# A change to a kernel

A Trainium2 kernel in raw Bass. Each change is traced through the code before it is run; then its result is given, and at the end why.

## The inputs

From the reference program:

~~~python
D_MODEL = 1024
BATCH = 1
SEQ = 256
DEPTH = 1
HEAD_DIM = 64
N_MOBA_HEADS = 6
N_DIFF_HEADS = 6
N_SB_HEADS = 6
DIFF_QK_DIM = HEAD_DIM // 2
MOBA_BLOCK = 256
MOBA_TOPK = 3
MOBA_Q_CHUNK = 64
Q_BLOCK = 128
D_FF = 2816
N_BRANCH = 3
LN_EPS = 1e-5
SUBLN_EPS = 1e-5
MOBA_W = N_MOBA_HEADS * HEAD_DIM
DIFF_QK_W = N_DIFF_HEADS * 2 * DIFF_QK_DIM
DIFF_V_W = N_DIFF_HEADS * HEAD_DIM
SB_W = N_SB_HEADS * HEAD_DIM
IN_SIZES = (MOBA_W, MOBA_W, MOBA_W, DIFF_QK_W, DIFF_QK_W, DIFF_V_W, SB_W, SB_W, SB_W, N_BRANCH * D_MODEL)
N_IN = 3 * MOBA_W + 2 * DIFF_QK_W + DIFF_V_W + 3 * SB_W + N_BRANCH * D_MODEL
F32 = jnp.float32
DEPTH_2 = 2
N_A_LAYERS = DEPTH_2 // 2
N_B_LAYERS = DEPTH_2 - N_A_LAYERS
CONV_WIDTH = 3
N_HEADS = 16
HEAD_DIM_2 = D_MODEL // N_HEADS
N_KV_GROUPS = 4
HEADS_PER_GROUP = N_HEADS // N_KV_GROUPS
CMP_BLOCK = 32
CMP_STRIDE = 16
CMP_HIDDEN = 4 * HEAD_DIM_2
SEL_BLOCK = 64
N_SELECT = 16
WINDOW = 512
N_KV_SLOTS = 6
QUERY_CHUNK = 32
EPS = 1e-6
def setup_inputs(seed=0):
    out = dict(first_inputs(seed))
    for name, value in second_inputs(seed + 1).items():
        if name != "x":
            out[name + "_2"] = value
    return out
def setup_inputs(seed=0):
    import zlib
    import numpy as np
    out = dict(_drawn_inputs(seed))
    spreads = {}
    factors = {'b_gate': 8.0,
     'diff_lambda': 3.325,
     'diff_subln_g': 8.0,
     'ffn_norm_2': 3.505,
     'kv_norm_2': 8.0,
     'cmp_pos_2': 2.876,
     'cmp_b1_2': 41.066,
     'k_norm_2': 8.0,
     'q_norm_2': 8.0}
    for name, (base, spread) in spreads.items():
        noise = np.random.default_rng([zlib.crc32(name.encode()), seed]).standard_normal(out[name].shape)
        drawn = base * np.exp(spread * noise) if base else spread * noise
        out[name] = __import__('jax').numpy.asarray(drawn.astype(out[name].dtype))
    for name, factor in factors.items():
        out[name] = (out[name] * factor).astype(out[name].dtype)
    return out
~~~

## The kernel

This version passes the check below. Parts that the changes do not touch are left out, as marked.

~~~python
from contextlib import ExitStack
import concourse.bass as bass
from concourse import mybir
F32 = mybir.dt.float32
F32R = mybir.dt.float32r
BF16 = mybir.dt.bfloat16
ALU = mybir.AluOpType
ACT = mybir.ActivationFunctionType
AX = mybir.AxisListType
P = 128
D = 1024
KC = D // P
S = 256
# ... lines 14 to 21 left out
HD = 64
# ... lines 23 to 33 left out
GROUPS = 4
PER_GROUP = 4
# ... lines 36 to 46 left out
def two_block_kernel(nc, t, out):
# ... lines 48 to 51 left out
    with ExitStack() as ctx:
# ... lines 53 to 62 left out
        x_sb = sb("x_sb", [P, NT, D])
# ... lines 64 to 66 left out
        gain = sb("gain", [P, 3, D])
# ... lines 68 to 79 left out
        bank = [ctx.enter_context(nc.psum_tensor(f"bank{i}", [P, 512], F32)) for i in range(8)]
# ... lines 81 to 84 left out
        X_PLACES = [(0, 0, bank[4]), (1, 0, bank[5]), (0, 1, bank[6]), (1, 1, bank[7])]
        MERGED_FIRST = [(0, 0, bank[6]), (1, 0, bank[7]), (0, 1, bank[0]), (1, 1, bank[1])]
        qk, v_mix, _, oT_hi, oT_lo, gates, b_gate, prob, probT, far, tmp, o_norm = layer_memory([
# ... lines 88 to 130 left out
        _, hT_hi, hT_lo, silu, h = layer_memory([
# ... lines 132 to 134 left out
        conv_v, conv_a, conv_c, conv_y, _, yT_hi, yT_lo, conv_b = layer_memory([
# ... lines 136 to 142 left out
        slab_used = sem("slab_used")
        loaded_x = [[sem(f"loaded_x{i}_{half}") for half in range(2)] for i in range(NT)]
# ... lines 145 to 150 left out
        last_half = sem("last_half")
        out_half = sem("out_half")
# ... lines 153 to 273 left out
        stored = sem("stored")
# ... lines 275 to 284 left out
        last = len(phases) - 1
        def has_ln(n):
            return n in ln_row
# ... lines 288 to 303 left out
        def normed_at(n, tt, which=None):
# ... lines 305 to 310 left out
        QKV = {"q, k of moba": ([(0, 256), (256, 256)], 4, 0), "k of moba, q of diff": ([(512, 256), (1152, 256)], 4, 4),
# ... lines 312 to 315 left out
        TILES = [("v of moba, sb",), ("v of diff",), ("q, k of moba",), ("k of moba, q of diff",), ("q, k of diff",),
# ... lines 317 to 390 left out
        def _(sp):
            def load(k, pieces):
                slot = k % SLOTS
                if k >= SLOTS:
                    sp.wait_ge(slab_used, k - SLOTS + 1)
                for dst, src in pieces(slot):
                    sp.dma_start(dst, src).then_inc(arrived[slot], 32 // len(pieces(slot)))
# ... lines 398 to 410 left out
            def gain_row(row, src, n_before):
                sp.dma_start(gain[:, row, :], src.partition_broadcast(P)).then_inc(gain_loaded[row], 16)
            def gains(n):
                if n > 0:
                    sp.wait_ge(normed, normed_before(n))
# ... lines 416 to 420 left out
            def x_part(tt, half):
                at = slice(half * 512, (half + 1) * 512)
                sp.dma_start(x_sb[:, tt, at], t["x"][0, tt * P:(tt + 1) * P, at]).then_inc(loaded_x[tt][half], 16)
            def opening_part(kh, chunks, done):
                dst = raw[:, kh, :].rearrange("p (k n) -> p k n", k=4)
                for at, w in ((0, ffn_weights(0)[0]), (256, ffn_weights(0)[1])):
                    sp.dma_start(dst[:, chunks, at:at + 256], half_rows(w, kh)[:, chunks, 0:256]).then_inc(done, 16)
# ... lines 428 to 435 left out
            for n, kind in enumerate(phases):
                s0 = first_slab[n]
                if kind == FFN:
# ... lines 439 to 450 left out
                    if n == 0:
                        for at, src in ((CONV_W, t["conv_w_2"][0].rearrange("w (k p) -> (w k) p", p=P)),
                                        (POS, t["cmp_pos_2"].rearrange("a (c q) d -> (a c) (q d)", q=2)),
                                        (CMP_B, t["cmp_b1_2"].rearrange("a (b p) -> (a b) p", p=P))):
                            sp.dma_start(z_sb[at:at + src.shape[0], 0, 0:P], src).then_inc(loaded_rows, 16)
                        for at, src in ((Q_NORM, t["q_norm_2"]), (K_NORM, t["k_norm_2"]), (SUBLN, t["diff_subln_g"])):
                            for twice in range(2):
                                sp.dma_start(z_sb[at:at + src.shape[0], 0, twice * HD:(twice + 1) * HD], src).then_inc(loaded_rows, 16)
                        sp.dma_start(z_sb[:, 1, 0:P], t["diff_lambda"][0].rearrange("a d -> (a d)").partition_broadcast(P)).then_inc(loaded_lam, 16)
# ... lines 460 to 465 left out
                elif kind == MIXER:
                    w = t["w_in"][0]
                    for d, (tile, kh) in enumerate(MIX_SLABS):
                        what = TILES[tile]
                        if d == ROUND[0].stop:
                            gains(n)
                            sp.wait_ge(normed, normed_before(n))
                            sp.dma_start(b_gate[:], t["b_gate"][0].partition_broadcast(P)).then_inc(loaded_mix, 16)
                        if what[0] == "gate":
                            c0 = GATE0 + what[1] * D + what[2] * 512
                            load(s0 + d, columns(w, kh, [(c0, 256), (c0 + 256, 256)]))
                        elif what[0] == "branch":
# ... lines 478 to 483 left out
                        else:
                            spans = QKV[what[0]][0]
                            load(s0 + d, columns(w, kh, spans, sum(c for _, c in spans)))
                    for d in range(KC // 2):
                        load(s0 + 32 + d, rows(t["w_out"][0], 2 * d))
                elif kind == CONV:
# ... lines 490 to 493 left out
                    for j in range(4):
                        for kh in range(2):
                            load(s0 + 4 + 2 * j + kh, columns(w, kh, [(D + 256 * j, 256), (2 * D + 256 * j, 256)]))
# ... lines 497 to 499 left out
                elif kind == KV:
# ... lines 501 to 504 left out
                    for kv in range(2):
                        for part in range(2):
                            src = t["cmp_w1_2"][kv, part * 1024:(part + 1) * 1024, :].rearrange("(k p) n -> p k n", p=P)
# ... lines 508 to 510 left out
                            load(s0 + 6 + 2 * kv + part, pieces)
                        if kv == 0:
                            for a in range(2):
                                sp.dma_start(cmp_w2[:, a, :, :], t["cmp_w2_2"][a].rearrange("(b p) d -> p b d", p=P)).then_inc(loaded_kv, 16)
                elif kind == NSA:
                    w = t["nsa_w_qg_2"][0]
                    for j in range(2):
                        for kh in range(2):
                            load(s0 + 2 * j + kh, columns(w, kh, [(512 * j, 256), (512 * j + 256, 256)]))
                    sp.wait_ge(normed, normed_before(n))
                    sp.dma_start(wg[:], w[:, D:D + 3 * NQ].rearrange("(k p) n -> p k n", p=P)).then_inc(loaded_wg, 16)
                    gains(n)
                    for d in range(KC // 2):
                        load(s0 + 4 + d, rows(t["nsa_w_o_2"][0], 2 * d))
            sp.wait_ge(summed, summed_before(last) + 1)
# ... lines 526 to 534 stand in the diff
            pool.wait_ge(pool_step, 1)
            pool.affine_select(out=ident[:], in_=ident[:], compare_op=ALU.not_equal, fill=1.0, base=0,
                               pattern=[[-1, P]], channel_multiplier=1).then_inc(pool_step, 1)
            pool.wait_ge(pool_step, 2)
            pool.tensor_copy(ident_b[:], ident[:]).then_inc(consts, 1)
            pool.memset(minus_half[:], -0.5).then_inc(pool_step, 1)
            pool.wait_ge(pool_step, 3)
            made = [3]
            def step(ins):
                made[0] += 1
                ins.then_inc(pool_step, 1)
                pool.wait_ge(pool_step, made[0])
# ... lines 547 to 557 left out
            for n, kind in enumerate(phases):
# ... lines 559 to 590 left out
                for tt in range(NT):
                    if has_ln(n):
# ... lines 593 to 600 left out
        def _(act):
# ... lines 602 to 617 left out
            def norm(n, tiles=range(NT)):
                if has_rms(n):
                    for tt in tiles:
                        for half in range(2):
                            if phases[n] == KV:
                                act.wait_ge(summed, summed_before(n))
                            elif half == 0:
                                act.wait_ge(row_half, rows_before[n] + tt + 1)
                            elif has_ln(n):
# ... lines 627 to 630 left out
                            nc.scalar.activation(z_sb[:, tt, at], x_sb[:, tt, at], ACT.Square,
                                                 accum_out=stats[:, total:total + 1]).then_inc(squared, 1)
            def boundary(n):
                split_to(first_slab[n + 1] + 5 - tail(n))
                if n < last:
                    for tt in range(NT):
# ... lines 637 to 640 left out
                        if tt == 0 and has_ln(n):
# ... lines 642 to 659 left out
            for n, kind in enumerate(phases):
                s0 = first_slab[n]
                if kind == MIXER:
                    def tile_out(tile):
                        what = TILES[tile]
                        if what[0] in QKV:
                            _, blocks, first = QKV[what[0]]
                            act.wait_ge(slab_used, s0 + MIX_SLABS.index((tile, 1)) + 1)
# ... lines 668 to 721 left out
                    def pair_out(p, src):
                        b = p // BC
                        if b > 0:
                            act.wait_ge(slab_used, s0 + branch_slab(b - 1, 1) + 1)
# ... lines 726 to 744 left out
                    def tiles(i, leave):
# ... lines 746 to 802 left out
                if kind == CONV:
                    split_to(s0 + 4)
                    for half in range(2):
                        act.wait_ge(slab_used, s0 + 2 * half + 2)
# ... lines 807 to 810 left out
                    for j in range(4):
                        k = s0 + 4 + 2 * j
                        split_to(k + LEAD)
                        act.wait_ge(slab_used, k + 2)
# ... lines 815 to 822 left out
                if kind == KV:
# ... lines 824 to 831 left out
                    def keys_out(slot, used):
                        v = (v_sel, v_win)[slot]
                        act.wait_ge(slab_used, s0 + used)
# ... lines 835 to 840 left out
                    act.wait_ge(slab_used, s0 + 5)
# ... lines 842 to 850 left out
                    def hidden_out(kv):
                        act.wait_ge(slab_used, s0 + 8 + 2 * kv)
# ... lines 853 to 868 left out
                if kind == NSA:
                    act.wait_ge(loaded_wg, 16)
                    nc.scalar.activation(wg_hi[:], wg[:], ACT.Copy).then_inc(wg_high, 1)
                    def squares(j, tt):
                        if tt == 0:
                            act.wait_ge(queries_psum, j + 1)
                        else:
                            act.wait_ge(slab_used, s0 + 2 * j + 2)
# ... lines 877 to 924 left out
                if kind == FFN:
# ... lines 926 to 931 left out
                    def feature_tile(j):
                        before, done = FT * f + j, joined_before[n] + j - token_tiles(n)
                        split_to(s0 + 2 * j + LEAD)
                        act.wait_ge(slab_used, s0 + 2 * j + 2)
# ... lines 936 to 946 left out
                    def tile(j):
# ... lines 948 to 953 left out
                        act.wait_ge(slab_used, s0 + 2 * j + 2)
# ... lines 955 to 972 left out
        def _(dve):
            steps = [0]
            def step(ins):
                steps[0] += 1
                ins.then_inc(dve_step, 1)
                dve.wait_ge(dve_step, steps[0])
            def split(k):
# ... lines 980 to 983 left out
                nc.vector.tensor_tensor(w_lo[:, slot, 0:width], raw[:, slot, 0:width],
                                        w_hi[:, slot, 0:width].bitcast(F32), ALU.subtract).then_inc(low_ready, 1)
# ... lines 986 to 990 left out
            def evacuate_input(index, order=TOKENS_FIRST, first=0):
                for place, (tt, q, src) in enumerate(order, first):
                    dve.wait_ge(xT_high, 4 * index + place + 1)
                    nc.vector.tensor_tensor(xT_lo[:, 4 * q:4 * q + 4, tt * P:(tt + 1) * P],
                                            src[:].rearrange("p (k m) -> p k m", k=4),
                                            xT_hi[:, 4 * q:4 * q + 4, tt * P:(tt + 1) * P].bitcast(F32),
                                            ALU.subtract).then_inc(xT_ready, 1)
            def add_output(n, tt, factor, y_at):
                if tt == 0:
# ... lines 1000 to 1011 stand in the diff
                        ins = nc.vector.scalar_tensor_tensor(out=part, in0=y, scalar=factor, in1=part,
                                                             op0=ALU.mult, op1=ALU.add)
                        if half == 0 and has_rms(n):
                            ins.then_inc(row_half, 1)
                        if tt == 1 and n == last and half == 0:
                            ins.then_inc(out_half, 1)
                ins.then_inc(summed, 1)
            def layer_norm(n, tt, factor):
                dve.wait_ge(summed, summed_before(n) + tt + 1)
                for half in range(2):
                    ins = nc.vector.bn_stats(bn[:, tt, half, :], x_sb[:, tt, half * 512:(half + 1) * 512])
                step(ins)
                step(nc.vector.bn_aggr(stats[:, 4 * tt:4 * tt + 2], bn[:, tt, :, :]))
                nc.vector.tensor_scalar(stats[:, 4 * tt + 2:4 * tt + 3], stats[:, 4 * tt + 1:4 * tt + 2], LN_EPS / factor ** 2, None,
                                        ALU.add).then_inc(spread, 1)
            def layer_norm_apply(n, tt):
# ... lines 1028 to 1035 stand in the diff
                    at = slice(half * 512, (half + 1) * 512)
                    nc.vector.scalar_tensor_tensor(out=x_sb[:, tt, at], in0=x_sb[:, tt, at], scalar=rstd, in1=gain[:, 1, at],
                                                   op0=ALU.mult, op1=ALU.add).then_inc(done, 1)
            def rms_norm(n, tt):
                mean = stats[:, 10 + 2 * tt:11 + 2 * tt]
                for half in range(2):
                    dve.wait_ge(squared, 2 * (NT * rms_uses[n] + tt) + half + 1)
                    if half == 0:
                        step(nc.vector.tensor_scalar(mean, stats[:, 8 + tt:9 + tt], 1.0 / D, RMS_EPS, ALU.mult, ALU.add))
                    else:
                        nc.vector.scalar_tensor_tensor(out=mean, in0=stats[:, 14 + tt:15 + tt], scalar=1.0 / D, in1=mean,
                                                       op0=ALU.mult, op1=ALU.add).then_inc(spread, 1)
                dve.wait_ge(rstd_ready, normed_at(n, tt, RMS))
                dve.wait_ge(gain_loaded[2], 16 * (rms_uses[n] + 1))
                for half, done in enumerate((input_half, normed)):
                    at = slice(half * 512, (half + 1) * 512)
                    nc.vector.scalar_tensor_tensor(out=z_sb[:, tt, at], in0=x_sb[:, tt, at], scalar=stats[:, 11 + 2 * tt:12 + 2 * tt],
                                                   in1=gain[:, 2, at], op0=ALU.mult, op1=ALU.mult).then_inc(done, 1)
            def boundary(n, factor, y_at):
                split_to(first_slab[n + 1] + (2 if has_ln(n) and not has_rms(n) else 1))
                for tt in range(NT):
                    add_output(n, tt, factor, y_at)
                    if has_ln(n):
                        layer_norm(n, tt, factor)
# ... lines 1060 to 1062 left out
                    if tt == 1 and not (has_ln(n) and has_rms(n)):
                        split_to(first_slab[n + 1] + (3 if has_ln(n) else 2))
                    if n < last:
# ... lines 1066 to 1069 left out
            def first_part(at, ready, done):
                dve.wait_ge(ready, 1)
                nc.vector.tensor_tensor(w_lo[:, 0, at], raw[:, 0, at], w_hi[:, 0, at].bitcast(F32), ALU.subtract).then_inc(done, 1)
# ... lines 1073 to 1082 left out
            def small_parameters():
# ... lines 1084 to 1087 left out
                nc.vector.tensor_reduce(lam_col[:, 0:2], dots, AX.X, ALU.add).then_inc(lam_dots, 1)
                dve.wait_ge(lam_exp, 1)
                step(nc.vector.tensor_tensor(lam_col[:, 4:5], lam_col[:, 3:4], lam_col[:, 2:3], ALU.subtract))
                step(nc.vector.tensor_scalar(lam_col[:, 5:6], lam_col[:, 4:5], -LAMBDA_INIT, None, ALU.add))
                step(nc.vector.tensor_scalar(lam_col[:, 6:7], cols[:, SUBLN:SUBLN + 1], 1.0 - LAMBDA_INIT, None, ALU.mult))
            minus_lam, out_gain = lam_col[:, 5:6], lam_col[:, 6:7]
            for n, kind in enumerate(phases):
                s0 = first_slab[n]
                if kind == MIXER:
                    def tile_out(tile):
                        what, src = TILES[tile], pair_of(tile)
                        if what[0] in QKV and QKV[what[0]][1] == 0:
                            dve.wait_ge(slab_used, s0 + MIX_SLABS.index((tile, 1)) + 1)
                            for tt in range(NT):
                                if what[0] == "v of moba, sb":
                                    nc.vector.tensor_copy(v_mix[:, tt, 2 * BW + 256:3 * BW], src[tt][:, BW:512])
                                c0 = 0 if what[0] == "v of moba, sb" else BW
                                nc.vector.tensor_copy(v_mix[:, tt, c0:c0 + BW], src[tt][:, 0:BW]).then_inc(pair_read[tile % 2], 1)
                        elif what[0] == "gate":
                            _, b, half = what
                            at = slice(half * 512, (half + 1) * 512)
                            dve.wait_ge(loaded_mix, 16)
                            dve.wait_ge(slab_used, s0 + MIX_SLABS.index((tile, 1)) + 1)
                            if b > 0:
                                dve.wait_ge(merged, 4 * b)
                            for tt in range(NT):
                                nc.vector.tensor_tensor(gates[:, tt, at], src[tt][:], b_gate[:, b, at], ALU.add).then_inc(gate_sum, 1)
                            dve.wait_ge(gate_sum, 4 * b + 2 * half + 2)
                            nc.vector.engine_nop().then_inc(pair_read[tile % 2], 2)
                        elif what[0] == "branch":
                            _, b, half = what
                            at = slice(half * 512, (half + 1) * 512)
                            dve.wait_ge(slab_used, s0 + branch_slab(b, half) + 1)
                            for tt in range(NT):
# ... lines 1122 to 1125 left out
                                else:
                                    dve.wait_ge(merged, 4 * b)
                                    step(nc.vector.tensor_tensor(gates[:, tt, at], gates[:, tt, at], src[tt][:], ALU.mult))
                                    nc.vector.tensor_tensor(y, y, gates[:, tt, at], ALU.add).then_inc(merged, 1)
# ... lines 1130 to 1152 left out
                    def weights_of(u):
                        b = u // HEADS
                        if b == STICK:
# ... lines 1156 to 1159 left out
                            for at in (ROWS_A, ROWS_B):
                                part, to = soft[:, at], stick[:, at]
                                ins = nc.vector.tensor_tensor_scan(to[:, ::-1], part[:, ::-1], part[:, ::-1], 0.0, ALU.add, ALU.max)
                            step(ins)
                            nc.vector.tensor_tensor(p, z, stick[:], ALU.subtract).then_inc(score_read, 1)
# ... lines 1165 to 1181 left out
                    def pair_spread(p):
                        dve.wait_ge(o_sums, p - BC + 1)
                        nc.vector.tensor_scalar(ms_of[p % 2], bank[7][:, S:2 * S], 1.0 / HD, SUBLN_EPS, ALU.mult, ALU.add).then_inc(o_spread, 1)
# ... lines 1185 to 1197 left out
                    def tiles(i):
# ... lines 1199 to 1255 left out
                if kind == CONV:
                    nc.vector.memset(conv_v[:, :, 0:2], 0.0)
                    split_to(s0 + 7)
                    for j in range(4):
# ... lines 1260 to 1279 left out
                        nc.vector.tensor_tensor(yT_lo[:, 2 * j:2 * j + 2, :], conv_y[:, j % 2, :].rearrange("p (k m) -> p k m", k=2),
                                                yT_hi[:, 2 * j:2 * j + 2, :].bitcast(F32), ALU.subtract).then_inc(yT_ready, 1)
                        split_to(s0 + 5 + 2 * j + LEAD)
                    boundary(n, 1.0, s0 + 16)
                if kind == KV:
# ... lines 1285 to 1296 left out
                    nc.vector.tensor_tensor(windows_of(xc_lo)[:, :, :, 16 * GROUPS:16 * GROUPS + 2],
                                            cols[:, POS:POS + 32].rearrange("p (a c q) -> p a q c", a=2, c=2),
                                            windows_of(xc_hi)[:, :, :, 16 * GROUPS:16 * GROUPS + 2].bitcast(F32), ALU.subtract).then_inc(xc_ready, 1)
# ... lines 1300 to 1302 left out
                    def keys_spread(slot):
# ... lines 1304 to 1306 left out
                        nc.vector.tensor_scalar(ms, ms, 1.0 / HD, RMS_EPS, ALU.mult, ALU.add).then_inc(key_spread, 1)
                    def keys_norm(slot):
                        dve.wait_ge(key_rstd, slot + 1)
                        dve.wait_ge(values_ready, NT * (slot + 1))
                        for tt in range(NT):
                            each = key_ms[:, slot, 1, tt * GROUPS:(tt + 1) * GROUPS].unsqueeze(2).to_broadcast([P, GROUPS, HD])
# ... lines 1313 to 1318 left out
                    for kv in range(2):
                        split_to(s0 + 6 + kv)
                        dve.wait_ge(xc_high, 1 + 4 * (kv + 1))
                        for gp in range(2):
                            src = bank[4 + kv][HD * gp:HD * (gp + 1), :]
                            for on in range(2):
                                nc.vector.tensor_tensor(window_tokens(xc_lo, on, kv, gp), every_other(src, on),
                                                        window_tokens(xc_hi, on, kv, gp).bitcast(F32), ALU.subtract).then_inc(xc_ready, 1)
# ... lines 1327 to 1348 left out
                    nc.vector.tensor_scalar(kc_ms[:, 1:2], kc_ms[:, 0:1], 1.0 / HD, RMS_EPS, ALU.mult, ALU.add).then_inc(kc_spread, 1)
                    dve.wait_ge(cmp_psum, 2)
                    for r in range(PER_GROUP):
                        part = slice(32 * r, 32 * (r + 1))
# ... lines 1353 to 1358 left out
                if kind == NSA:
                    dve.wait_ge(wg_high, 1)
                    nc.vector.tensor_tensor(wg_lo[:], wg[:], wg_hi[:].bitcast(F32), ALU.subtract).then_inc(wg_ready, 1)
                    def queries_spread(j, tt):
# ... lines 1363 to 1365 left out
                        nc.vector.tensor_scalar(ms, ms, 1.0 / HD, RMS_EPS, ALU.mult, ALU.add).then_inc(q_spread, 1)
                    def queries_norm(j, tt):
                        dve.wait_ge(q_rstd, NT * j + tt + 1)
                        for gp in range(2):
                            at = 256 * gp
                            each = q_ms[:, j, 1, 8 * tt + 4 * gp:8 * tt + 4 * gp + 4].unsqueeze(2).to_broadcast([P, PER_GROUP, HD])
# ... lines 1372 to 1416 left out
                    def add_unit(w):
# ... lines 1418 to 1420 left out
                        if w == 0:
                            for tt in range(NT):
                                for i in (0, 2):
                                    at = slice(tt * PER_GROUP + i, tt * PER_GROUP + i + 2)
                                    each = sel_coef[:, 0, tt, i:i + 2].unsqueeze(2).to_broadcast([P, 2, HD])
# ... lines 1426 to 1430 left out
                        each = sel_coef[:, w % 2, :, :].rearrange("p t r -> p (t r)").unsqueeze(2).to_broadcast([P, NT * PER_GROUP, HD])
                        step(nc.vector.tensor_tensor(sel_add[:].rearrange("p (r d) -> p r d", d=HD),
                                                     bank[6 + w % 2][:].rearrange("p (r d) -> p r d", d=HD), each, ALU.mult))
                        nc.vector.tensor_tensor(z_w, z_w, sel_add[:].rearrange("p (t g n) -> p t g n", t=NT, g=2), ALU.add).then_inc(attended, 1)
# ... lines 1435 to 1467 left out
                    nc.vector.tensor_tensor(cmp_l, cmp_l, per_head(top), ALU.subtract).then_inc(cmp_shifted, 1)
# ... lines 1469 to 1513 left out
                if kind == FFN:
                    f = ffn_number[n]
                    def hidden(j):
                        dve.wait_ge(hT_high, FT * f + j + 1)
                        nc.vector.tensor_tensor(hT_lo[:, 2 * j:2 * j + 2, :],
                                                hidden_bank(n, j)[:].rearrange("p (c m) -> p c m", c=2),
                                                hT_hi[:, 2 * j:2 * j + 2, :].bitcast(F32),
                                                ALU.subtract).then_inc(hT_ready, 1)
                    def feature_tile(j):
                        done = joined_before[n] + j - token_tiles(n)
                        split_to(s0 + 2 * j + LEAD)
                        for fb in range(4):
                            part, joined = ((silu, gate_joined), (h, up_joined))[fb // 2]
                            dve.wait_ge(low_half, 4 * done + fb + 1)
                            ins = nc.vector.tensor_tensor(part[:, fb % 2, :], FEATURES[j % 2][fb][:, 0:S], part[:, fb % 2, :], ALU.add)
# ... lines 1529 to 1534 left out
                        nc.vector.tensor_tensor(hT_lo[:, 2 * j:2 * j + 2, :], h[:], hT_hi[:, 2 * j:2 * j + 2, :].bitcast(F32),
                                                ALU.subtract).then_inc(hT_ready, 1)
                        split_to(s0 + 2 * j + 1 + LEAD)
                    def tile(j):
# ... lines 1539 to 1543 left out
                        if j > 0 or n > 0 and not (has_ln(n - 1) and has_rms(n - 1)):
# ... lines 1545 to 1556 left out
                    for j in range(3):
                        tile(j)
                        if behind_kv(n) and j == 1:
                            dve.wait_ge(kcT_psum, 1)
                            for gp in range(2):
                                part = slice(HD * gp, HD * (gp + 1))
                                src = bank[6][part, P:P + GROUPS * 16].rearrange("p (j g n) -> p j g n", j=2, g=2)[:, :, gp, :]
                                ins = nc.vector.tensor_scalar(k_cmp[part, :, 16 * gp:16 * (gp + 1)], src, cols[part, K_NORM:K_NORM + 1], None, ALU.mult)
# ... lines 1565 to 1577 left out
        def _(pe):
# ... lines 1579 to 1585 left out
                        k = 4 * q + c
                        ins = nc.tensor.transpose(dst[:, c * P:(c + 1) * P], src[:, tt, k * P:(k + 1) * P], ident[:])
                    ins.then_inc(xT_psum, 1)
            def next_input(n, tt):
                pe.wait_ge(input_half, NT * (n - 1) + tt + 1)
                transpose_input(operand(n), TOKENS_FIRST[2 * tt:2 * tt + 1])
                pe.wait_ge(normed, normed_at(n - 1, tt))
                transpose_input(operand(n), TOKENS_FIRST[2 * tt + 1:2 * tt + 2])
            def slab_view(slot, chunks, width):
                hi = w_hi[:, slot, 0:chunks * width].rearrange("p (k n) -> p k n", k=chunks)
# ... lines 1596 to 1605 stand in the diff
                        nc.tensor.matmul(o, lhs_hi[:, 2 * d + c, toks], hi[:, c, at], start=d == 0 and c == 0, stop=False,
                                         skip_group_check=True)
                    for i, (c, toks, at, o) in enumerate(each):
                        if between and i == len(each) // 2:
                            between()
                        nc.tensor.matmul(o, lhs_lo[:, 2 * d + c, toks], hi[:, c, at], start=False, stop=False, skip_group_check=True)
                    if not known:
                        pe.wait_ge(low_ready, s0 + d + 1)
                    for c, toks, at, o in each:
                        ins = nc.tensor.matmul(o, lhs_hi[:, 2 * d + c, toks], lo[:, c, at], start=False, stop=d == slabs - 1 and c == 1,
                                               skip_group_check=True)
                    return ins
                first = slabs - tail(n)
                for d in range(first):
                    ready(d)
                    if d == 0 and second_free:
                        part(d, [0])
                        second_free()
                        ins = part(d, [1], True)
                    else:
                        ins = part(d, range(NT))
                    ins.then_inc(slab_used, 1)
                    if d == 0 and behind_first:
                        behind_first()
                for tt in range(NT):
                    for d in range(first, slabs):
                        between = None
                        if tt == 0:
                            ready(d)
                        elif d == slabs - 1 and n < last:
# ... lines 1636 to 1642 stand in the diff
                            ins.then_inc(slab_used, 1)
                        elif d == slabs - 1:
                            ins.then_inc(y_ready, 1)
            def feature_slab(k, kh, banks, blocks):
                hi, lo = slab_view(k % SLOTS, 4, 512)
                pe.wait_ge(high_ready, k + 1)
                for c in range(4):
                    for fb in range(blocks):
                        at, o = slice(fb * P, (fb + 1) * P), banks[fb // 2][:, (fb % 2) * S:(fb % 2 + 1) * S]
                        nc.tensor.matmul(o, hi[:, c, at], xT_hi[:, 4 * kh + c, :], start=kh == 0 and c == 0 and fb % 2 == 0, stop=False,
# ... lines 1653 to 1668 left out
            def slab_high(k, kh, width, at, dst, shared=False, tiles=range(NT), between=None):
                hi, lo = slab_view(k % SLOTS, 4, width)
                each = [(c, tt, slice(tt * P, (tt + 1) * P)) for c in range(4) for tt in tiles]
                pe.wait_ge(high_ready, k + 1)
                for c, tt, toks in each:
                    nc.tensor.matmul(dst(tt), xT_hi[:, 4 * kh + c, toks], hi[:, c, at], start=kh == 0 and c == 0 and not (shared and tt),
                                     stop=False, skip_group_check=True)
                if between:
                    between()
                for c, tt, toks in each:
                    nc.tensor.matmul(dst(tt), xT_lo[:, 4 * kh + c, toks], hi[:, c, at], start=False, stop=False, skip_group_check=True)
            def slab_low(k, kh, width, at, dst, tiles=range(NT)):
                hi, lo = slab_view(k % SLOTS, 4, width)
                pe.wait_ge(low_ready, k + 1)
                for c in range(4):
                    for tt in tiles:
# ... lines 1685 to 1687 left out
            def token_slab(k, kh, width, at, dst, shared=False, tiles=range(NT), between=None):
                slab_high(k, kh, width, at, dst, shared, tiles, between)
                return slab_low(k, kh, width, at, dst, tiles)
# ... lines 1691 to 1707 left out
            def gates_in(half, kh, tt):
                ins = token_slab(first_slab[CONV_AT] + 2 * half + kh, kh, 512, slice(0, 512), lambda tt: bank[2 * half + tt][:], tiles=[tt])
                if tt == NT - 1:
                    ins.then_inc(slab_used, 1)
# ... lines 1712 to 1717 left out
            def x_input(place):
                tt, q, _ = X_PLACES[place]
                pe.wait_ge(loaded_x[tt][q], 16)
                transpose_input(x_sb, X_PLACES[place:place + 1])
            def first_products(tt, chunks, lows):
                toks, (hi, lo) = slice(tt * P, (tt + 1) * P), slab_view(0, 4, 512)
                for x, w in [(xT_hi, lo)] if lows else [(xT_hi, hi), (xT_lo, hi)]:
                    for c in chunks:
                        ins = nc.tensor.matmul(bank[tt][:], x[:, c, toks], w[:, c, :], start=x is xT_hi and not lows and c == 0, stop=False,
                                               skip_group_check=True)
                return ins
            def second_products():
                hi, lo = slab_view(1, 4, 512)
                for done, chunks in ((second_high, range(0, 2)), (high_ready, range(2, 4))):
                    pe.wait_ge(done, 2 if done is high_ready else 1)
# ... lines 1733 to 1737 left out
                slab_low(1, 1, 512, slice(0, 512), lambda tt: bank[tt][:]).then_inc(slab_used, 1)
            def busy(count):
                for _ in range(count):
# ... lines 1741 to 1762 left out
            first_products(1, range(4), True).then_inc(slab_used, 1)
            for n, kind in enumerate(phases):
                s0 = first_slab[n]
                if kind == FFN:
                    f = ffn_number[n]
                    def gate_up(j, kh, tiles=range(NT)):
                        ins = token_slab(s0 + 2 * j + kh, kh, 512, slice(0, 512), lambda tt: bank[2 * (j % 2) + tt][:], tiles=tiles)
                        if NT - 1 in tiles:
                            ins.then_inc(slab_used, 1)
# ... lines 1772 to 1780 left out
                    def features(j, kh):
# ... lines 1782 to 1795 left out
                        ins.then_inc(slab_used, 1)
# ... lines 1797 to 1837 left out
                    elif has_ln(n - 1) and has_rms(n - 1):
# ... lines 1839 to 1850 left out
                        for kh in range(2):
                            slab_low(s0 + 2 + kh, kh, 512, slice(0, 512), lambda tt: bank[2 + tt][:]).then_inc(slab_used, 1)
# ... lines 1853 to 1875 left out
                if kind == MIXER:
                    def slab(d, tokens=range(NT), between=None):
# ... lines 1878 to 1882 left out
                        if behind_branch:
                            _, b, half = TILES[tile - 2]
                            for tt in range(NT):
                                pe.wait_ge(merged, 4 * b + 2 * half + tt + 1)
                                slab_high(k, kh, 512, slice(0, 512), lambda tt: banks[tt][:], tiles=[tt],
                                          between=between if tt == NT - 1 else None)
# ... lines 1889 to 1891 left out
                        elif what[0] == "branch":
# ... lines 1893 to 1895 left out
                            for c in range(BC):
                                for tt in range(NT):
                                    toks = slice(tt * P, (tt + 1) * P)
                                    ins = product(banks[tt][:], oT_hi[:, c, toks], oT_lo[:, c, toks], hi[:, c, :], lo[:, c, :],
                                                  c == 0, c == BC - 1)
                        else:
                            spans, blocks, _ = QKV[what[0]]
# ... lines 1903 to 1909 left out
                        if NT - 1 in tokens:
                            ins.then_inc(slab_used, 1)
# ... lines 1912 to 1950 left out
                    def pair_outputs(p):
# ... lines 1952 to 1960 left out
                        halves = [bank[7][HD * e:HD * (e + 1), :] for e in range(2)]
# ... lines 1962 to 2013 left out
                if kind == CONV:
                    by_token(n, [lambda tt, half=half, kh=kh: gates_in(half, kh, tt) for half in range(2) for kh in range(2)], 2)
                    for j in range(4):
# ... lines 2017 to 2020 left out
                        for kh in range(2):
                            feature_slab(s0 + 4 + 2 * j + kh, kh, [bank[4 * (j % 2)], bank[4 * (j % 2) + 1]], 4)\
                                .then_inc(slab_used, 1)
# ... lines 2024 to 2035 left out
                if kind == KV:
                    def keys_values(d, slot, kh, tt):
                        ins = token_slab(s0 + d, kh, 512, slice(0, 512), lambda tt: bank[2 * slot + tt][:], tiles=[tt])
                        if tt == NT - 1:
                            ins.then_inc(slab_used, 1)
                    by_token(n, [lambda tt, d=d: keys_values(d, d // 2, d % 2, tt) for d in range(3)], 2)
                    for kh in range(2):
                        feature_slab(s0 + 3 + kh, kh, [bank[4], bank[5]], 4).then_inc(slab_used, 1)
# ... lines 2044 to 2047 left out
                    for kv in range(2):
                        pe.wait_ge(xc_ready, 1 + 4 * (kv + 1))
                        for part in range(2):
# ... lines 2051 to 2064 left out
                            ins.then_inc(slab_used, 1)
# ... lines 2066 to 2070 left out
                if kind == NSA:
# ... lines 2072 to 2091 left out
                    def queries_at(j, kh, tt):
                        pe.wait_ge(xT_ready, 4 * inputs_before(n) + 2 * tt + kh + 1)
                        ins = token_slab(s0 + 2 * j + kh, kh, 512, slice(0, 512), lambda tt: bank[Q_IN[j][tt]][:], tiles=[tt])
                        if tt == NT - 1:
                            ins.then_inc(slab_used, 1)
# ... lines 2097 to 2233 left out
~~~

## The check

Each version is built for the chip and then run in the instruction-level simulator with its race detector on. The run must end, and the outputs must be finite and agree with the reference within bounds. A version can fail by a data race, a semaphore race, a deadlock, NaN or inf, wrong values, a read of memory that it has not written, or a refusal by the build. The simulator fills memory that was never written with NaN and refuses most reads of bytes that still belong to an earlier tile.

## Change 1, to the kernel above

~~~diff
--- before.py
+++ after.py
@@ -526,9 +526,11 @@
             sp.dma_start(out[0:P, :], x_sb[:, 0, :]).then_inc(stored, 16)
             sp.wait_ge(out_half, 1)
             sp.dma_start(out[P:2 * P, 0:512], x_sb[:, 1, 0:512]).then_inc(stored, 16)
+            sp.wait_ge(out_half, 2)
+            sp.dma_start(out[P:2 * P, 512:768], x_sb[:, 1, 512:768]).then_inc(stored, 16)
             sp.wait_ge(summed, summed_before(last) + 2)
-            sp.dma_start(out[P:2 * P, 512:D], x_sb[:, 1, 512:D]).then_inc(stored, 16)
-            sp.wait_ge(stored, 16 * 3)
+            sp.dma_start(out[P:2 * P, 768:D], x_sb[:, 1, 768:D]).then_inc(stored, 16)
+            sp.wait_ge(stored, 16 * 4)
         @block.gpsimd
         def _(pool):
             pool.memset(ident[:], 0.0).then_inc(pool_step, 1)
@@ -1000,12 +1002,18 @@
                     dve.wait_ge(y_ready, y_layers[n] + 1)
                     dve.wait_ge(xT_psum, 4 * (inputs_before(n) + 1))
                 for half in range(2):
-                    if tt == 1 and n == last and half == 0:
-                        dve.wait_ge(last_half, 1)
+                    if tt == 1 and n == last:
+                        dve.wait_ge(last_half, half + 1)
                     elif tt == 1:
                         dve.wait_ge(slab_used, y_at)
                     part, y = x_sb[:, tt, half * 512:(half + 1) * 512], Y[tt][half][:]
-                    if has_ln(n):
+                    if tt == 1 and n == last and half == 1:
+                        nc.vector.scalar_tensor_tensor(out=part[:, 0:256], in0=y[:, 0:256], scalar=factor, in1=part[:, 0:256],
+                                                       op0=ALU.mult, op1=ALU.add).then_inc(out_half, 1)
+                        dve.wait_ge(slab_used, y_at)
+                        ins = nc.vector.scalar_tensor_tensor(out=part[:, 256:512], in0=y[:, 256:512], scalar=factor, in1=part[:, 256:512],
+                                                             op0=ALU.mult, op1=ALU.add)
+                    elif has_ln(n):
                         ins = nc.vector.scalar_tensor_tensor(out=part, in0=part, scalar=ALPHA / factor, in1=y,
                                                              op0=ALU.mult, op1=ALU.add)
                     else:
@@ -1028,8 +1036,11 @@
                 xt, mean, rstd = x_sb[:, tt, :], stats[:, 4 * tt:4 * tt + 1], stats[:, 4 * tt + 3:4 * tt + 4]
                 dve.wait_ge(gain_loaded[0], 16 * (ln_uses[n] + 1))
                 dve.wait_ge(gain_loaded[1], 16 * (ln_uses[n] + 1))
-                step(nc.vector.scalar_tensor_tensor(out=xt, in0=xt, scalar=mean, in1=gain[:, 0, :],
-                                                    op0=ALU.subtract, op1=ALU.mult))
+                for half in range(2):
+                    at = slice(half * 512, (half + 1) * 512)
+                    ins = nc.vector.scalar_tensor_tensor(out=xt[:, at], in0=xt[:, at], scalar=mean, in1=gain[:, 0, at],
+                                                         op0=ALU.subtract, op1=ALU.mult)
+                step(ins)
                 dve.wait_ge(rstd_ready, normed_at(n, tt, LN))
                 first_half = row_half if has_rms(n) else input_half
                 for half, done in enumerate((first_half, normed)):
@@ -1596,10 +1607,13 @@
                 lo = w_lo[:, slot, 0:chunks * width].rearrange("p (k n) -> p k n", k=chunks)
                 return hi, lo
             def project(n, s0, slabs, lhs_hi, lhs_lo, ready, second_free=None, behind_first=None):
-                def part(d, tiles, known=False, between=None, halves=range(2)):
+                def part(d, tiles, known=False, between=None, halves=range(2), quarter=None):
                     hi, lo = slab_view((s0 + d) % SLOTS, 2, D)
                     each = [(c, slice(tt * P, (tt + 1) * P), slice(half * 512, (half + 1) * 512), Y[tt][half][:])
                             for c in range(2) for tt in tiles for half in halves]
+                    if quarter is not None:
+                        of = slice(256 * quarter, 256 * (quarter + 1))
+                        each = [(c, toks, slice(512 + of.start, 512 + of.stop), o[:, of]) for c, toks, _, o in each]
                     if not known:
                         pe.wait_ge(high_ready, s0 + d + 1)
                     for c, toks, at, o in each:
@@ -1636,7 +1650,8 @@
                             between = lambda: next_input(n + 1, 0)
                         if n == last and tt == 1 and d == slabs - 1:
                             part(d, [1], True, halves=[0]).then_inc(last_half, 1)
-                            ins = part(d, [1], True, halves=[1])
+                            part(d, [1], True, halves=[1], quarter=0).then_inc(last_half, 1)
+                            ins = part(d, [1], True, halves=[1], quarter=1)
                         else:
                             ins = part(d, [tt], tt == 1, between)
                         if tt == 1:
~~~

### Trace

1. Inventory.
 - sp hunk: the store of `x_sb[:, 1, 512:D]` becomes two stores, 512:768 behind `out_half` >= 2 and 768:D behind `summed`. The final wait on `stored` becomes 64.
 - `add_output` hunk: for tt == 1 and n == last, both halves wait on `last_half` (1, then 2). Half 1 becomes two 256-column operations. The first increments `out_half`; the second stands behind `slab_used` >= y_at.
 - `layer_norm_apply` hunk: one 1024-column operation becomes two of 512, with `step` on the second.
 - `part` hunk: new argument `quarter`, which narrows the weight columns and the output slice.
 - `project` hunk: the last slab of token tile 1 becomes three calls: half 0, half 1 quarter 0, half 1 quarter 1. The first two increment `last_half`.

2. The store side. `stored` gets 16 from each of: rows 0:128; rows 128:256 columns 0:512; columns 512:768; columns 768:1024. That is 4 × 16 = 64, and the wait is `16 * 4`. The column ranges tile 0..1024 with no gap or overlap. No intermediate value of `stored` is waited on, so the mixed completions of four DMAs in flight cannot satisfy the wait early.

3. `out_half` values. Half 0 goes to the old `else` branch and increments it at `if tt == 1 and n == last and half == 0`, giving 1. Half 1's first quarter gives 2. Both increments come from VectorE, in order. sp waits 1, then 2. The DMA of 512:768 reads columns written by `out=part[:, 0:256]`, with part = 512:1024, so exactly 512:768. The DVE operation that follows writes 768:1024, disjoint from that read. The store of 768:D waits `summed_before(last) + 2`, from `ins.then_inc(summed, 1)`, where `ins` is the second quarter. Closed.

4. Does the new branch skip a layer norm formula? It uses y*factor + x, the non-LN form. In the version before, `out_half` was incremented only inside the `else` of `if has_ln(n)`, and sp waited on it. As that version passes, has_ln(last) is false, so the formula is the right one. A `row_half` increment occurs only at half == 0, which is unaffected.

5. `layer_norm_apply`. First operation: x columns 0:512 with gain row 0 columns 0:512; second: 512:1024. mean is a [P,1] column, written by `bn_aggr` under `step`. The two operations touch disjoint x columns, so nothing between them needs a wait. Is the first one's result covered before the apply loop reads half 0? `step(ins)` waits for the second operation's completion; the Trainium skill states that the VectorE queue is strict FIFO, and one DVE operation stands between the half-0 write and its reader, with a wait on that later operation. `bn_stats` over two halves followed by one `step` has the same structure. `at` and `ins` are local names, and the following loop sets `at` again. `xt[:, at]` is a slice of a [128, 1024] view; legal. Closed.

6. `quarter` geometry. For halves=[1], `each` holds (c, toks, 512:1024, Y[1][1]) for c = 0, 1. Quarter 0: of = 0:256, weights 512:768, output `o[:, 0:256]`. Quarter 1: of = 256:512, weights 768:1024, output `o[:, 256:512]`. `slab_view(..., 2, D)` gives 1024 columns per chunk, so both are in bounds. Each call issues 2 (hi·hi) + 2 (lo·hi) + 2 (hi·lo) = 6 matmuls of 256 columns, the same terms as before. `start=d == 0 and c == 0` is false at the last slab (d = slabs - 1), so no has_written bits are cleared and accumulation goes on. Values are right.

7. `last_half` values. PE: half 0 gives 1, quarter 0 gives 2, quarter 1 goes on to `slab_used`. MATMULs complete in program order, so 2 means columns 0:256 of Y[1][1] are final. DVE waits 1 for half 0 and 2 for half 1. All increments come from PE, all before anything depends on DVE, so no cycle. The wait for `slab_used` >= y_at stands before the second quarter. Closed as to counts.

8. Half 0 against PE's next work: after `last_half` = 1, DVE reads Y[1][0] while PE writes Y[1][1]. Is that a shared bank? Each half output is 512 fp32 columns = 2048 bytes, one whole bank, so the two halves lie in different banks. Clean.

9. Half 1 quarter 0 against PE's next work. After `last_half` = 2, DVE issues the read `in0=y[:, 0:256]`, with y = Y[1][1]. PE, with no wait (`known` is True, so both `high_ready` and `low_ready` waits are skipped, and `between` is None), issues `part(d, [1], True, halves=[1], quarter=1)`: 6 matmuls into `o[:, 256:512]` of that same Y[1][1]. Byte ranges: read 0..1023, written 1024..2047, disjoint bytes but one 2 KiB bank. Partitions: tokens 128 wide, so all four quadrants on both sides.

10. Does anything order them? DVE's wait on `slab_used` >= y_at comes after the quarter-0 read, not before it. PE has no wait on `out_half` or any DVE semaphore there. The Trainium skill's PSUM page says that a TensorE write and a VectorE read on one bank × quadrant at once raise `PSUM_COLLISION`, even at disjoint columns, and that guarding must go by bank rather than by address. Step 7's finality of the bytes does not help.

11. Could timing hide it? Six 256-column matmuls take at least about 6 × 107 ns, roughly 640 ns, warm. The DVE read of 256 fp32 columns starts as soon as the increment of quarter 0 arrives, if DVE has finished half 0 (started when `last_half` = 1, six 256-column matmuls earlier than 2). Half 0's 512 columns take about 0.7 µs, comparable with quarter 0, so the quarter read starts near the start of PE's quarter 1. Overlap is likely, and in any case no semaphore excludes it.

12. Weighing. Stores, semaphore values, formula and layer norm split all close. The one open pair is the VectorE read of Y[1][1] columns 0:256 against TensorE writes to columns 256:512 of the same bank, at the tail of the last phase. The forecast is a PSUM bank conflict reported as a data race; the remaining doubt is whether the detector judges by bank or by bytes.

Verdict before the run: it fails with a data race (chance of passing: 17 in 100).

### Result

The version failed with a data race.

~~~text
PsumBankConflict: PSUM bank conflict (core 0): DVE READ(bank7) and the earlier PE WRITE(bank7) both use PSUM bank 7, partitions 0-31, and nothing orders them: the earlier instruction is PE instruction #8508 and engine DVE is only synchronized with PE instructions through #8502.
Prior Instruction I-14900 :  PE Matmult out=[dt.float32@bank7_set+256:[[512, 128], [1, 256]]] in=[dt.float32r@w_lo_set+7936:[[12288, 128], [1, 256]], dt.float32r@hT_hi_set+5504:[[5632, 128], [1, 128]]] start_tensor_calc=False stop_tensor_calc=True tile_size=(128, 128) tile_position=(0, 0)  update:S[slab_used]++1
Current Instruction I-5337 : DVE TensorScalarPtr wait:S[last_half]>=2 out=[dt.float32@x_sb_set+1536:[[2048, 128], [1, 256]]] in=[dt.float32@bank7_set:[[512, 128], [1, 256]], 0.5, dt.float32@x_sb_set+1536:[[2048, 128], [1, 256]]] op0=AluOpType.mult reverse0=False op1=AluOpType.add reverse1=False apply_transpose=False is_tensor_scalar_addr=False is_scalar_tensor_tensor=True is_tensor_tensor_scan=False negate_second_output=False  update:S[out_half]++1
~~~

## Trying a fix

Step 10 found this: DVE I-5337 reads bank7 columns 0:256 after `last_half` >= 2 (PE #8502), while quarter 1 writes from bank7+256 through #8508. Making PE wait for `out_half` >= 2 orders that read before quarter 1 and keeps the early third store.

~~~diff
--- before.py
+++ after.py
@@ -1652,4 +1652,5 @@
                             part(d, [1], True, halves=[0]).then_inc(last_half, 1)
                             part(d, [1], True, halves=[1], quarter=0).then_inc(last_half, 1)
+                            pe.wait_ge(out_half, 2)
                             ins = part(d, [1], True, halves=[1], quarter=1)
                         else:
~~~

The second `out_half` increment sits on the VectorE operation that reads bank 7, so its completion precedes every matmul of quarter 1. The new risk is a cycle, but both VectorE increments need only `last_half` 1 and 2, which PE gives before its wait; `slab_used` is awaited afterwards. Counts, values and stores stay as traced. The left-out boundary lines could still hold a VectorE wait on the last slab, which looks unlikely. Chance of passing: 93 in 100.

The patched version passed the check.

The pass confirms that the wait on `out_half` >= 2 orders the bank 7 read before quarter 1 and brings no deadlock; the patched version was not run on a chip. The patch cures the fault and keeps the quarters and the early third store. It gives up the overlap of the quarter 1 matmuls with VectorE's half 0 and quarter 0 work. The forecast's remark on the left-out boundary lines was a guess, marked as such.

## Why change 1 failed

The deciding rule, applied in the message and stated by the Trainium skill's PSUM page, is that two engines on the same bank and the same 32-partition quadrant need ordering, whatever the columns.

Before the change, half 1 was one group of matmuls and one VectorE operation behind `slab_used` >= `y_at`, which the last matmul posts.

A chip would be harmed too if the accesses overlap: the skill page gives `PSUM_COLLISION` and mostly wrong data for the reader.

The trace in hindsight. The forecast before the run was right. Steps 9 and 10 decided it and hold.

Step 11's "Overlap is likely" was an estimate that no run timed. Step 8's separate banks rest on size, since the `Y` table is not printed.

The failing run settles step 12's doubt: the detector judges by bank and partitions, not by bytes. The patched version shows that the order of the two accesses was what was missing; the split into quarters could stay.

To carry over. When a change splits one PSUM bank's accumulation into column pieces so that VectorE or ScalarE can read the first early, check that every later TensorE write to that bank and to any 32-partition quadrant that the read touches is ordered with the read; finished bytes and disjoint columns are not enough.
